# A change to a kernel

A Trainium2 kernel in raw Bass. Each change is traced through the code before it is run; then its result is given, and at the end why.

## The inputs

From the reference program:

~~~python
D_MODEL = 1024
BATCH = 1
SEQ = 256
DEPTH = 2
CHUNK = 64
SB_BLOCK = 128
EPS = 1e-6
GLA_HEADS = 4
GLA_HEAD_K = 64
GLA_HEAD_V = 128
GLA_DK = GLA_HEADS * GLA_HEAD_K
GLA_DV = GLA_HEADS * GLA_HEAD_V
GLA_GATE_RANK = 16
GLA_GATE_NORMALIZER = 16.0
SB_HEADS = 8
SB_HEAD_DIM = 64
SB_D = SB_HEADS * SB_HEAD_DIM
MIX_WIDTH = GLA_DV + SB_D
IN_WIDTH = 2 * GLA_DK + 2 * GLA_DV + GLA_GATE_RANK + 3 * SB_D
CONV_WIDTH = 31
D_FF = -(-8 * D_MODEL // (3 * 256)) * 256
N_EVEN = (DEPTH + 1) // 2
N_ODD = DEPTH // 2
DEPTH_2 = 1
RET_HEADS = 4
RET_QK_DIM = 256
RET_V_DIM = 256
RET_QK = RET_HEADS * RET_QK_DIM
RET_V = RET_HEADS * RET_V_DIM
POOL_WINDOWS = (2, 4, 8, 16)
POOL_GROUPS = 4
POOL_GROUP_DIM = 256
POOL_WIDTH = POOL_GROUPS * POOL_GROUP_DIM
N_BRANCH = 2
IN_WIDTH_2 = 2 * RET_QK + 2 * RET_V + POOL_WIDTH + N_BRANCH * D_MODEL
D_FF_2 = 2816
ROPE_BASE = 10000.0
NORM_EPS = 1e-6
FFN_RES_WEIGHT = 0.5
_drawn_inputs = setup_inputs
def setup_inputs(seed=0):
    out = dict(first_inputs(seed))
    for name, value in second_inputs(seed + 1).items():
        if name != "x":
            out[name + "_2"] = value
    return out
def setup_inputs(seed=0):
    import zlib
    import numpy as np
    out = dict(_drawn_inputs(seed))
    spreads = {}
    factors = {'hy_sb_q_norm': 4.607,
     'hy_sb_k_norm': 5.044,
     'cv_b_pw1': 5.343,
     'cv_ln_b': 5.667,
     'cv_b_pw2': 3.514,
     'norm_ffn1_2': 8.0,
     'norm_mix_2': 5.706,
     'gate_bias_2': 8.0,
     'pool_scale_2': 25.351,
     'norm_ffn2_2': 29.088,
     'norm_final_2': 8.269}
    for name, (base, spread) in spreads.items():
        noise = np.random.default_rng([zlib.crc32(name.encode()), seed]).standard_normal(out[name].shape)
        drawn = base * np.exp(spread * noise) if base else spread * noise
        out[name] = __import__('jax').numpy.asarray(drawn.astype(out[name].dtype))
    for name, factor in factors.items():
        out[name] = (out[name] * factor).astype(out[name].dtype)
    return out
~~~

## The kernel

This version passes the check below. Parts that the changes do not touch are left out, as marked.

~~~python
from contextlib import ExitStack
import concourse.bass as bass
from concourse import mybir
P = 128
D = 1024
T = 256
FC = 11
UC = 2048
R = 4
S = 4
F32 = mybir.dt.float32
F32R = mybir.dt.float32r
ALU = mybir.AluOpType
ACT = mybir.ActivationFunctionType
AXX = mybir.AxisListType.X
EPS = 1e-6
NK = {"ident": 0, "later": 128, "ones": 256, "mask": 384, "rest": 640, "blk": 768}
NKW = 770
PAR = {"mix0": 0, "ffn0": 8, "mix1": 16, "ffn1": 24, "n1": 32, "nm": 40, "n2": 48, "gla": 56, "gq": 57, "gk": 58,
       "b_dw": 59, "ln_g": 67, "ln_b": 75, "pool": 83, "w_dw": 91}
PARW = 91 + 8 * 31
UNITS = {"sq": 2, "sk": 2, "sv": 2, "gqk": 2, "gv": 2, "gr": 2, "hout": 4, "ff0": 33, "pw1": 8, "pw2": 4, "ff1": 33,
         "ffa": 33, "p": 4, "pw": 1, "gp": 8, "q": 4, "k": 4, "v": 4, "gret": 4, "gu": 8, "out2": 4, "ffb": 33}
def build(nc, xin, wst, wg, wg2, cst, par, brow, cosin, rmask, pmat, out):
    NU = wst.shape[0]
    assert NU == sum(UNITS.values())
    with ExitStack() as ctx:
        def sb(name, shape, dt=F32):
            return ctx.enter_context(nc.sbuf_tensor(name, shape, dt))
        class Engine:
            def __init__(self, name):
                self.name, self.items, self.count, self.seen = name, [], 0, {}
                self.sem = ctx.enter_context(nc.semaphore("done_" + name))
            def wait(self, *tokens):
                for tok in tokens:
                    if tok is None:
                        continue
                    if isinstance(tok, list):
                        self.wait(*tok)
                        continue
                    sem, value = tok
                    if self.seen.get(sem.name, 0) < value:
                        self.seen[sem.name] = value
                        self.items.append(lambda e, sem=sem, value=value: e.wait_ge(sem, value))
            def do(self, fn, *tokens, inc=True):
                self.wait(*tokens)
                if not inc:
                    self.items.append(fn)
                    return None
                self.count += 1
                self.items.append(lambda e: fn(e).then_inc(self.sem, 1))
                return self.sem, self.count
        pe, act, dve, pool, sp = Engine("pe"), Engine("act"), Engine("dve"), Engine("pool"), Engine("sp")
# ... lines 54 to 56 left out
        xh = sb("xh", [P, 8, T], F32R)
        xl = sb("xl", [P, 8, T], F32R)
        yh = sb("yh", [P, 8, T], F32R)
        yl = sb("yl", [P, 8, T], F32R)
# ... lines 61 to 63 left out
        st = sb("st", [P, 96])
        sil = sb("sil", [P, 2, T])
        hid = sb("hid", [P, 2, T])
        AR = sb("AR", [P, 14080])
        ps = [ctx.enter_context(nc.psum_tensor(f"ps{i}", [P, 512], F32)) for i in range(8)]
        free = [None] * 8
        def const(name, n=P):
            return kc[:, NK[name]:NK[name] + n]
        def parm(name, k=0, n=1):
            return pr[:, PAR[name] + k:PAR[name] + k + n]
        ident = const("ident")
        slot_sem = [ctx.enter_context(nc.semaphore(f"raw{i}")) for i in range(R)]
        def load(dst, src, *tokens):
            sem = ctx.enter_context(nc.semaphore(f"load{len(sp.items)}"))
            sp.wait(*tokens)
            sp.items.append(lambda e: e.dma_start(dst, src).then_inc(sem, 16))
            return sem, 16
        hi_done, lo_done, unit_done = {}, {}, {}
        loaded = [0]
        split = [0]
        def load_unit():
            v = loaded[0]
            if v < NU and (v < R or v - R in lo_done):
                sp.wait(lo_done.get(v - R))
                sem = slot_sem[v % R]
                sp.items.append(lambda e: e.dma_start(raw[:, v % R, :], wst[v]).then_inc(sem, 16))
                loaded[0] += 1
                return True
            return False
        def pump(most=S):
            while True:
                while load_unit():
# ... lines 96 to 108 left out
        plan, here = {}, [0]
        def later(n, fn):
            plan.setdefault(here[0] + n, []).append(fn)
        def gap():
            for fn in plan.pop(here[0], []):
                fn()
            here[0] += 1
        def gaps_left():
            while plan:
                gap()
        def take(n, ahead=True):
            pump(S if ahead else 1)
            us = list(range(at[0], at[0] + n))
            at[0] += n
            for u in us:
                assert u in lo_done
            return us
        def mm3(o, ah, al, bh, bl, start, stop, skip=False, inc=False):
            pe.do(lambda e: e.matmul(o, ah, bh, start=start, stop=False, skip_group_check=skip), inc=False)
            pe.do(lambda e: e.matmul(o, ah, bl, start=False, stop=False, skip_group_check=skip), inc=False)
            return pe.do(lambda e: e.matmul(o, al, bh, start=False, stop=stop, skip_group_check=skip), inc=inc)
        def mm(o, a, b, start=True, stop=True, skip=False, inc=True, deps=()):
            return pe.do(lambda e: e.matmul(o, a, b, start=start, stop=stop, skip_group_check=skip), *deps, inc=inc)
        def tr(o, i, deps=(), inc=True):
            return pe.do(lambda e: e.transpose(o, i, ident[0:i.shape[0], 0:i.shape[0]]), *deps, inc=inc)
        def A(out_, in_, func, *deps, scale=1.0, bias=0.0, accum=None):
            return act.do(lambda e: e.activation(out_, in_, func, bias=bias, scale=scale, accum_out=accum)
                          if accum is not None else e.activation(out_, in_, func, bias=bias, scale=scale), *deps)
        def tables(name):
            act.do(lambda e: e.preload_act_table_set(name), inc=False)
        def TT(out_, a, b, op, *deps, eng=dve):
            return eng.do(lambda e: e.tensor_tensor(out_, a, b, op), *deps)
        def TS(out_, a, s1, s2, op0, op1, *deps, eng=dve):
            if op1 is None:
                return eng.do(lambda e: e.tensor_scalar(out_, a, s1, None, op0), *deps)
            return eng.do(lambda e: e.tensor_scalar(out_, a, s1, s2, op0, op1), *deps)
        def STT(out_, a, s, b, op0, op1, *deps):
            return dve.do(lambda e: e.scalar_tensor_tensor(out=out_, in0=a, scalar=s, in1=b, op0=op0, op1=op1), *deps)
        def rsqrt(out_, ss, n, *deps):
            a = TS(out_, ss, 1.0 / n, EPS, ALU.mult, ALU.add, *deps)
            return TT(out_, out_, nhalf[:, 0:out_.shape[1]], ALU.pow, a, nhalf_t, eng=pool)
        flip = [0]
        def tbank():
            flip[0] ^= 1
            return 6 + flip[0]
        def xpose_half(src, t, half, dh, dl, gain, ready, *freed):
            b = tbank()
            cols = slice(P * t, P * t + P)
# ... lines 157 to 171 left out
            return d
        def xpose(src, t, dh, dl, gain, ready, *freed):
            return [xpose_half(src, t, half, dh, dl, gain, ready[half], *freed) for half in range(2)]
        nhalf = sb("nhalf", [P, T])
# ... lines 176 to 178 left out
        x_ready = [[None, None], [None, None]]
        x_used = [None]
        y_used = [None]
        h_ready = [[None, None], [None, None]]
# ... lines 183 to 185 left out
        junk_used = [None]
        def norm(t, name):
            x_ready[t] = xpose(h[:, t, :], t, xh, xl, lambda k: parm(name, k), h_ready[t], x_used[0])
            a = A(junk, h[:, t, :], ACT.Square, *h_ready[t], junk_used[0], accum=ss[:, t:t + 1])
            junk_used[0] = a
            rstd_ready[t] = rsqrt(rstd[:, t:t + 1], ss[:, t:t + 1], D, a, rstd_used[t])
        def in_chunk(evac, second=None, banks=(4, 5), lhs=None):
            us = take(2, not second)
            lh, ll, ready = lhs or (xh, xl, x_ready)
            for t in range(2):
                b = banks[t]
                pe.wait(free[b])
                for j, u in enumerate(us):
                    pe.wait(lo_done[u], ready[t][j])
                    for k in range(4):
                        kk = 4 * j + k
                        tok = mm3(ps[b][:, :], lh[:, kk, P * t:P * t + P], ll[:, kk, P * t:P * t + P],
                                  whi[:, u % S, 512 * k:512 * k + 512], wlo[:, u % S, 512 * k:512 * k + 512],
                                  kk == 0, kk == 7, inc=k == 3)
                    if t == 1:
                        unit_done[u] = tok
                    if j == 1:
                        evac(t, b, tok)
                    if second and t == 0 and j == 0:
                        second()
                        pump()
                    gap()
                    if t == 1 and j == 0:
                        pump()
            return tok
        def out_part(u, t, k0, lh, ll, ready, first, last):
# ... lines 217 to 228 left out
            return tok
        def out_unit(k0, lh, ll, ready, first):
            u, = take(1)
            for t in range(2):
                tok = out_part(u, t, k0, lh, ll, ready, first, False)
            return tok
        def out_last(k0s, lh, ll, readies, weight, following):
            us = take(2)
            for n in range(2):
                tok = out_part(us[n], 0, k0s[n], lh, ll, readies[n], False, n == 1)
            residual(0, tok, weight)
            out_part(us[0], 1, k0s[0], lh, ll, readies[0], False, False)
            if following:
                norm(0, following)
            tok = out_part(us[1], 1, k0s[1], lh, ll, readies[1], False, True)
            residual(1, tok, weight)
            return tok
        def residual(t, tok, weight=1.0):
            for half in range(2):
                cols = slice(512 * half, 512 * half + 512)
                b = 2 * t + half
                if weight == 1.0:
                    d = TT(h[:, t, cols], ps[b][:, :], h[:, t, cols], ALU.add, tok, h_ready[t][half])
                else:
                    d = STT(h[:, t, cols], ps[b][:, :], weight, h[:, t, cols], ALU.mult, ALU.add, tok,
                            h_ready[t][half])
                h_ready[t][half] = free[b] = d
        def square_out(lh, ll, ready, following, ks=(0, 2, 4, 6)):
            def r(k):
                return [ready[t][k * len(ready[t]) // 8] for t in range(2)]
            for n in range(2):
                out_unit(ks[n], lh, ll, r(ks[n]), n == 0)
            return out_last(ks[2:], lh, ll, (r(ks[2]), r(ks[3])), 1.0, following)
        def ffn(name, weight, following):
            ht_ready = {}
            hid_read = [None, None]
            sil_read = [None, None]
            down_done = {}
            def evac(j):
                def f(t, b, tok):
                    a = A(sil[:, t, :], ps[b][:, 0:256], ACT.Silu, tok, rstd_ready[t], sil_read[t],
                          scale=rstd[:, t:t + 1])
                    d = STT(hid[:, t, :], ps[b][:, 256:512], rstd[:, t:t + 1], sil[:, t, :], ALU.mult, ALU.mult,
                            a, hid_read[t])
                    free[b] = sil_read[t] = rstd_used[t] = d
                    hid_done[t] = d
                return f
            def turn(j):
                b = tbank()
                for t in range(2):
                    for k in range(2):
                        tok = tr(ps[b][:, 256 * k + P * t:256 * k + P * t + P], hid[:, t, P * k:P * k + P],
                                 (hid_done[t], free[b]), inc=k == 1)
                    hid_read[t] = tok
                k0 = 2 * (j % 4)
                a = A(yh[:, k0:k0 + 2, :], ps[b][:, :].rearrange("p (k c) -> p k c", k=2), ACT.Copy, tok,
                      down_done.get(j - 4), y_used[0])
                d = TT(yl[:, k0:k0 + 2, :], ps[b][:, :].rearrange("p (k c) -> p k c", k=2),
                       yh[:, k0:k0 + 2, :].bitcast(F32), ALU.subtract, a)
                free[b] = ht_ready[j] = d
            def down(j):
                down_done[j] = out_unit(2 * (j % 4), yh, yl, [ht_ready[j]] * 2, j == 0)
            def down(j):
                down_done[j] = out_unit(2 * (j % 4), yh, yl, [ht_ready[j]] * 2, j == 0)
            hid_done = [None, None]
            for j in range(FC):
                if j:
                    later(0, lambda: turn(j - 1))
                x_tok = in_chunk(evac(j), second=(lambda: norm(1, name)) if j == 0 else None)
                if 0 < j < FC - 2:
                    down(j - 1)
            x_used[0] = x_tok
            down(FC - 3)
            turn(FC - 1)
            j = FC - 2
            y_used[0] = out_last([2 * (i % 4) for i in (j, j + 1)], yh, yl, [[ht_ready[i]] * 2 for i in (j, j + 1)],
                                 weight, following)
        def ar(start, *shape):
            n = 1
            for s in shape:
                n *= s
            v = AR[:, start:start + n]
            names = "abcd"[:len(shape)]
            if len(shape) > 1:
                v = v.rearrange(f"p ({' '.join(names)}) -> p {' '.join(names)}",
                                **{c: s for c, s in zip(names, shape)})
            return v
# ... lines 316 to 326 left out
        tok_bg = load(bg, brow["b_gate"])
        while load_unit():
            pass
        for t in range(2):
            h_ready[t] = [tok_x[t], tok_x[t]]
        pe.wait(tok_k)
        dve.wait(tok_p, tok_k)
        act.wait(tok_p, tok_k)
        pool.wait(tok_k)
        gqn = ar(640, 2, 512)
        gvn = ar(1664, 2, 512)
        srn = ar(2688, 2, 512)
        svn = ar(3712, 2, 512)
        sqn = ar(4736, 2, 512)
        sqT = ar(5760, 4, T)
        skT = ar(6784, 4, T)
        tmp = ar(7808, 2, 512)
        mixn = ar(8832, 2, D)
        gqT = ar(10880, 2, T)
        la = ar(11392, 2, T)
        zt = ar(11904, 3, 384)
        wgh = sb("wgh", [P, 256], F32R)
        wgl = sb("wgl", [P, 256], F32R)
        gq8 = st[:, 4:5]
        tables("natural_log_exp_and_others")
        read = {}
        def heads_evac(dst, gain, gain_tok, key):
            def f(t, b, tok):
                a = A(sqn[:, t, :], ps[b][:, :], ACT.Copy, tok, rstd_ready[t], read.get(("sqn", t)),
                      scale=rstd[:, t:t + 1])
                free[b] = a
                q3 = sqn[:, t, :].rearrange("p (h d) -> p h d", h=8)
                t3 = tmp[:, t, :].rearrange("p (h d) -> p h d", h=8)
                s8 = st[:, 8 + 8 * t:16 + 8 * t]
                d = TT(tmp[:, t, :], sqn[:, t, :], sqn[:, t, :], ALU.mult, a, read.get(("tmp", t)))
                d = dve.do(lambda e: e.tensor_reduce(s8, t3, AXX, ALU.add), d)
                d = rsqrt(s8, s8, 64, d)
                d = TT(t3, q3, s8.unsqueeze(2).to_broadcast([P, 8, 64]), ALU.mult, d)
                read[("sqn", t)] = d
                def turned():
                    b2 = tbank()
                    for i in range(4):
                        tk = tr(ps[b2][:, P * i:P * i + P], tmp[:, t, P * i:P * i + P], (d, free[b2]), inc=i == 3)
                    read[("tmp", t)] = tk
                    free[b2] = key[t] = A(dst[:, :, P * t:P * t + P],
                                          ps[b2][:, :].rearrange("p (k c) -> p k c", k=4), ACT.Copy, tk, gain_tok,
                                          scale=gain)
                later(3 if t == 0 else 2, turned)
            return f
        def plain(dst, key, func=ACT.Copy):
            def f(t, b, tok):
                free[b] = key[t] = A(dst[:, t, :], ps[b][:, :], func, tok, rstd_ready[t], scale=rstd[:, t:t + 1])
            return f
        sq_t, sk_t, sv_t, gqk_t, gv_t, gr_t = ([None, None] for _ in range(6))
        norm(0, "mix0")
        pump()
        g_a = act.do(lambda e: e.copy(wgh[:, 0:128], wgr), tok_wg)
        g_d = TT(wgl[:, 0:128], wgr, wgh[:, 0:128].bitcast(F32), ALU.subtract, g_a)
        g_z = [act.do(lambda e, w=w: e.copy(w[:, 128:256], wgr), tok_wg) for w in (wgh, wgl)]
        gq8_t = TS(gq8, parm("gq"), 0.125, None, ALU.mult, None)
        in_chunk(heads_evac(sqT, gq8, gq8_t, sq_t), second=lambda: norm(1, "mix0"))
        in_chunk(heads_evac(skT, parm("gk"), None, sk_t))
        glT = AR[0:16, 13088:13344]
        la2 = la.rearrange("p a b -> p (a b)")
        e1 = ar(7808, 512)
        gl = {}
        def gate_rank():
            b = tbank()
            pe.wait(free[b], g_d, g_z)
            for k in range(8):
                tok = mm3(ps[b][:, 0:256], wgh[:, 16 * k:16 * k + P], wgl[:, 16 * k:16 * k + P], xh[:, k, :],
                          xl[:, k, :], k == 0, k == 7, inc=k == 7)
            free[b] = gl["glT"] = A(glT, ps[b][0:16, 0:256], ACT.Copy, tok, junk_used[0])
        def gate_log():
            b = tbank()
            pe.wait(gl["glT"], tok_wg2, free[b])
            for t in range(2):
                tok = mm(ps[b][:, 256 * t:256 * t + 256], glT[:, P * t:P * t + P], wg2s, inc=t == 1)
            for t in range(2):
                d = STT(la[:, t, :], ps[b][:, 256 * t:256 * t + 256], rstd[:, t:t + 1], bg, ALU.mult, ALU.add, tok,
# ... lines 407 to 429 left out
        def z_scores(i):
            pr0, j = 64 * (i % 2), i // 2
            kT, qT = skT[pr0:pr0 + 64, j, :], sqT[pr0:pr0 + 64, j, :]
            z = ps[0]
            pe.wait(free[0], *sq_t, *sk_t)
            mm(z[:, 0:256], kT[:, 0:128], qT[:, 0:256], inc=False)
            tok = mm(z[:, 256:384], kT[:, 128:256], qT[:, 128:256])
# ... lines 437 to 472 left out
        def turn_q():
            b = tbank()
            for j in range(2):
                for t in range(2):
                    c = 256 * j + P * t
                    tok = tr(ps[b][:, c:c + P], gqn[:, t, P * j:P * j + P], (gqk_t[t], free[b]),
                             inc=j == 1 and t == 1)
            gl["q"] = free[b] = A(gqT, ps[b][:, :].rearrange("p (j c) -> p j c", j=2), ACT.Copy, tok, scale=0.125)
        def keys():
            e3 = e1.rearrange("p (t c) -> p t c", t=2)
            gl["k"] = TT(gqn[:, :, 256:512], gqn[:, :, 256:512], e3, ALU.mult, gl["e"], *gqk_t)
# ... lines 484 to 505 left out
        def queried(n):
            t, c = divmod(n, 2)
            rows = slice(64 * c, 64 * c + 64)
            ob = tbank()
            pe.wait(s_done[n], gl["q"], free[ob])
            for j in range(2):
                o_done[n] = mm(ps[ob][rows, 256 * j:256 * j + 256], gqT[:, j, 64 * n:64 * n + 64],
                               sts[n % 2][:, j, :], inc=j == 1)
            g_done[n] = free[ob] = A(mixn[rows, t, 0:512], ps[ob][rows, :], ACT.Copy, o_done[n])
        gla_out = [None, None]
        def gla_norm(t):
            m = mixn[:, t, 0:512]
            m3 = m.rearrange("p (h d) -> p h d", h=4)
            tp = tmp[:, t, :]
            tp3 = tp.rearrange("p (h d) -> p h d", h=4)
            s4 = st[:, 32 + 4 * t:36 + 4 * t]
            d = TT(tp, m, m, ALU.mult, g_done[2 * t], g_done[2 * t + 1], gl["k"])
            d = dve.do(lambda e: e.tensor_reduce(s4, tp3, AXX, ALU.add), d)
            d = rsqrt(s4, s4, 128, d)
            gla_out[t] = TT(m3, m3, s4.unsqueeze(2).to_broadcast([P, 4, 128]), ALU.mult, d)
        steps = [[] for _ in range(22)]
        first = [2, 3, 5, 7, 8, 10, 12, 13]
        for i in range(8):
            steps[first[i] + 3].append(lambda i=i: z_values(i))
        for i in range(8):
            steps[first[i] + 2].append(lambda i=i: z_between(i))
        for i in range(8):
            steps[first[i]].append(lambda i=i: z_scores(i))
        steps[1].append(gate_rank)
        steps[4].append(gate_log)
        steps[6].append(decays)
        steps[8].append(turn_q)
        steps[9].append(keys)
        for n, (s0, s1) in enumerate(((10, 11), (11, 13), (13, 14), (14, 15))):
            steps[s0].append(lambda n=n: state(n))
            steps[s1].append(lambda n=n: queried(n))
        steps[14].append(lambda: gla_norm(0))
        for n, fns in enumerate(steps):
            for fn in fns:
                later(n, fn)
        in_chunk(plain(svn, sv_t))
        in_chunk(plain(gqn, gqk_t))
        in_chunk(plain(gvn, gv_t))
        x_used[0] = in_chunk(plain(srn, gr_t))
        gla_norm(1)
        gaps_left()
        tables("silu_and_others")
        for t in range(2):
            gr_t[t] = A(srn[:, t, :], srn[:, t, :], ACT.Silu, gr_t[t])
        y_ready = [None, None]
        for t in range(2):
            m = mixn[:, t, 0:512]
            gla_out[t] = TT(m, m, srn[:, t, :], ALU.mult, gla_out[t], gr_t[t])
        for t in range(2):
            y_ready[t] = [xpose_half(mixn[:, t, :], t, 0, yh, yl, lambda k: parm("gla"), gla_out[t], y_used[0]),
                          [sb_ready[0], sb_ready[1]]]
        y_used[0] = square_out(yh, yl, y_ready, "ffn0", (4, 6, 0, 2))
        arena_free = [y_used[0], list(free)]
        ffn("ffn0", 1.0, "mix1")
        ND, NP_ = 5, 3
        bp1 = ar(0, 2048)
        bp2 = ar(2048, 1024)
        t_bp1 = load(bp1, brow["b_pw1"], *arena_free)
        t_bp2 = load(bp2, brow["b_pw2"])
        glu = ar(3072, 2, 512)
        upad = ar(4096, 8, 286)
        cv = ar(6384, 8, T)
        sq = ar(8432, 8, T)
        mu = ar(10480, T)
        dg = ar(10736, 2, P)
        u2 = ar(10992, 2, 256)
        wlow = ar(11504, 31 * NP_)
        wdh = sb("wdh", [P, 31 * NP_], F32R)
        z0 = pool.do(lambda e: e.memset(upad[:, :, 0:30], 0.0), *arena_free)
        gl_read, gl_done, up_t = {}, [None, None], [None] * 8
        cvt = [None] * 8
        wd_a = act.do(lambda e: e.copy(wdh[:, :], parm("w_dw", 31 * ND, 31 * NP_)))
        wd_d = TT(wlow, parm("w_dw", 31 * ND, 31 * NP_), wdh[:, :].bitcast(F32), ALU.subtract, wd_a, *arena_free)
        NDG = 16
        diag_t, diag_used, diag_next = {}, {}, [0]
        def diagonals(most=31 * NP_):
            while diag_next[0] < most and (diag_next[0] < NDG or diag_next[0] - NDG in diag_used):
                n = diag_next[0]
                o = (slice(None), (n % NDG) // 2, slice(P * (n % 2), P * (n % 2) + P))
                diag_next[0] += 1
                f = diag_used.get(n - NDG)
                a = A(yh[o], ident, ACT.Copy, wd_a, f, y_used[0], scale=wdh[:, n:n + 1].bitcast(F32))
                c = TS(yl[o], ident, wlow[:, n:n + 1], 1.0, ALU.mult, ALU.mult, wd_d, f, y_used[0], eng=pool)
                diag_t[n] = [a, c]
        def glu_evac(j):
            def f(t, b, tok):
                ga, gb = glu[:, t, 0:256], glu[:, t, 256:512]
                bias = bp1[:, 512 * j:512 * j + 512]
                d = STT(glu[:, t, :], ps[b][:, :], rstd[:, t:t + 1], bias, ALU.mult, ALU.add, tok, t_bp1,
                        rstd_ready[t])
                free[b] = rstd_used[t] = d
                a = A(gb, gb, ACT.Sigmoid, d)
                gl_done[t] = TT(u2[:, t, :], ga, gb, ALU.mult, a, gl_read.get(t))
            return f
        def glu_turn(j):
            b = tbank()
            for t in range(2):
                for k in range(2):
                    tok = tr(ps[b][:, 256 * k + P * t:256 * k + P * t + P], u2[:, t, P * k:P * k + P],
                             (gl_done[t], free[b]), inc=k == 1)
                gl_read[t] = tok
            a = A(upad[:, 2 * j:2 * j + 2, 30:286], ps[b][:, :].rearrange("p (k c) -> p k c", k=2), ACT.Copy, tok, z0)
            free[b] = up_t[2 * j] = up_t[2 * j + 1] = a
        def taps(c, lo, hi):
            for w in range(lo, hi):
                if w == 0:
                    d = TS(cv[:, c, :], upad[:, c, 0:256], parm("w_dw", 31 * c), parm("b_dw", c), ALU.mult, ALU.add,
                           up_t[c], z0)
                else:
                    d = STT(cv[:, c, :], upad[:, c, w:w + 256], parm("w_dw", 31 * c + w), cv[:, c, :], ALU.mult,
                            ALU.add, cvt[c])
                cvt[c] = d
        todo = [(c, w) for cs in ((0, 1), (2, 3, 4)) for w in range(31) for c in cs]
        def some_taps(n, most):
            while n and todo and todo[0][0] < most and up_t[todo[0][0]]:
                c, w = todo.pop(0)
                taps(c, w, w + 1)
                n -= 1
        for j in range(4):
            later(3, lambda j=j: diagonals(4 * j + 4))
            if j:
                later(0, lambda j=j: glu_turn(j - 1))
                for g in range(4):
                    later(g, lambda j=j: some_taps(3, 2 * j))
            tokc = in_chunk(glu_evac(j), second=(lambda: norm(1, "mix1")) if j == 0 else None)
        x_used[0] = tokc
        glu_turn(3)
        xf = [x[:, :, :].rearrange("p k c -> p (k c)") for x in (xh, xl)]
        uh, ul = (x[:, 0:286 * NP_].rearrange("p (k c) -> p k c", k=NP_) for x in xf)
        uview = upad[:, ND:8, :]
        a = A(uh, uview, ACT.Copy, up_t[7], z0, tokc)
        u_t = TT(ul, uview, uh.bitcast(F32), ALU.subtract, a)
        cb = [ps[4], ps[5], ps[0]]
        cbi = [4, 5, 0]
        for n in range(31 * NP_):
            c, w = divmod(n, 31)
            if w == 0:
                pe.wait(u_t, free[cbi[c]])
            pe.wait(*diag_t[n])
            o = (slice(None), (n % NDG) // 2, slice(P * (n % 2), P * (n % 2) + P))
            diag_used[n] = mm3(cb[c][:, 0:256], yh[o], yl[o], uh[:, c, w:w + 256], ul[:, c, w:w + 256], w == 0,
                               w == 30, inc=True)
            diagonals()
            if n % 2:
                some_taps(4 if n % 4 == 1 else 3, ND)
            if w == 30:
                a = A(cv[:, ND + c, :], cb[c][:, 0:256], ACT.Identity, diag_used[n], bias=parm("b_dw", ND + c))
                free[cbi[c]] = cvt[ND + c] = a
        some_taps(1000, ND)
        y_used[0] = diag_used[31 * NP_ - 1]
        pe.wait(free[1])
        order = [0, 1, 2, 3, 5, 6, 7, 4]
        for n, c in enumerate(order):
            tok = mm(ps[1][:, 0:256], const("ones"), cv[:, c, :], start=n == 0, stop=n == 7, deps=(cvt[c],),
                     inc=n == 7)
        a = A(mu, ps[1][:, 0:256], ACT.Copy, tok, scale=1.0 / D)
        free[1] = a
        mub = mu.unsqueeze(1).to_broadcast([P, 4, T])
        sqd = []
        for half in range(2):
            cs = slice(4 * half, 4 * half + 4)
            d = TT(cv[:, cs, :], cv[:, cs, :], mub, ALU.subtract, a)
            sqd.append(A(sq[:, cs, :], cv[:, cs, :], ACT.Square, d))
        pe.wait(free[2])
        d = TT(sq[:, 0:4, :], sq[:, 0:4, :], sq[:, 4:8, :], ALU.add, *sqd)
        d = TT(sq[:, 0:2, :], sq[:, 0:2, :], sq[:, 2:4, :], ALU.add, d)
        for t in range(2):
            for c in range(2):
                tok = mm(ps[2][:, t:t + 1], sq[:, c, P * t:P * t + P], const("ones", 1), start=c == 0, stop=c == 1,
                         deps=(d,), inc=c == 1)
        d = TS(st[:, 48:50], ps[2][:, 0:2], 1.0 / D, EPS, ALU.mult, ALU.add, tok)
        free[2] = d
        d = TT(st[:, 48:50], st[:, 48:50], nhalf[:, 0:2], ALU.pow, d, eng=pool)
        for t in range(2):
            d1 = TS(dg[:, t, :], ident, st[:, 48 + t:49 + t], 1.0, ALU.mult, ALU.mult, d)
        pe.wait(free[3])
        tok = mm(ps[3][:, 0:256], const("ones"), dg.rearrange("p t c -> p (t c)"), deps=(d1,))
        rsb = ps[3][:, 0:256].unsqueeze(1).to_broadcast([P, 2, T])
        scaled = [slice(2 * g, 2 * g + 2) for g in range(4)]
        done, acts = [], []
        for g in range(5):
            if g < 4:
                cs = scaled[g]
                d = TT(cv[:, cs, :], cv[:, cs, :], rsb, ALU.mult, tok)
                free[3] = d
                for c in (2 * g, 2 * g + 1):
                    a = A(cv[:, c, :], cv[:, c, :], ACT.Silu, d, scale=parm("ln_g", c), bias=parm("ln_b", c))
                acts.append(A(yh[:, cs, :], cv[:, cs, :], ACT.Copy, a, y_used[0]))
            if g:
                cs = scaled[g - 1]
                done.append(TT(yl[:, cs, :], cv[:, cs, :], yh[:, cs, :].bitcast(F32), ALU.subtract, acts[g - 1],
                               y_used[0]))
        for t in range(2):
            for half in range(2):
                cols = slice(512 * half, 512 * half + 512)
                h_ready[t][half] = TT(h[:, t, cols], h[:, t, cols], bp2[:, cols], ALU.add, h_ready[t][half], t_bp2,
                                      x_ready[t], junk_used[0])
        y_used[0] = square_out(yh, yl, [done, done], "ffn1")
        arena_free = [y_used[0], list(free)]
        ffn("ffn1", 1.0, "n1")
        ffn("n1", 0.5, "nm")
        gb = ar(0, 2048)
        cosn = ar(2048, 2, 2, 128)
        rm = ar(2560, 4, 384)
        pm = ar(4096, 4, 384)
        t_gb = load(gb, brow["gate_bias"], *arena_free)
        t_cs = load(cosn.rearrange("p a b c -> p (a b c)"), cosin)
        t_rm = load(rm.rearrange("p a b -> p (a b)"), rmask)
        t_pm = load(pm.rearrange("p a b -> p (a b)"), pmat)
        merged = ar(5632, 2, D)
        qT = ar(7680, 4, T)
        kT = ar(8704, 4, T)
        sig0 = ar(7680, 2, D)
        vn = ar(9728, 2, 1024)
        pn = ar(9728, 2, 1024)
        ro = ar(11776, 2, 512)
        sc = [ar(12800, 384), ar(13696, 384)]
        gt = ar(13184, 512)
        rtmp = ar(13184, 256)
        p_t = [[None, None], [None, None]]
        def p_evac(j):
            def f(t, b, tok):
                free[b] = p_t[j][t] = A(pn[:, t, 512 * j:512 * j + 512], ps[b][:, :], ACT.Copy, tok, rstd_ready[t],
                                        scale=rstd[:, t:t + 1])
            return f
        pl_ready, pn_read = {}, [None]
        def pooled(g):
            b = tbank()
            pe.wait(free[b], *p_t[g // 2], t_pm)
            for c in (2 * g, 2 * g + 1):
                o = 256 * (c % 2)
                cols = slice(P * c, P * c + P)
                mm(ps[b][:, o:o + 256], pn[:, 0, cols], pm[:, g, 0:256], start=c % 2 == 0, stop=False, skip=True,
                   inc=False)
                tok = mm(ps[b][:, o + 128:o + 256], pn[:, 1, cols], pm[:, g, 256:384], start=False, stop=True,
                         skip=True)
            src = ps[b][:, :].rearrange("p (k c) -> p k c", k=2)
            a = A(yh[:, 2 * g:2 * g + 2, :], src, ACT.Copy, tok, y_used[0])
            d = TT(yl[:, 2 * g:2 * g + 2, :], src, yh[:, 2 * g:2 * g + 2, :].bitcast(F32), ALU.subtract, a)
            free[b] = pl_ready[g] = d
            pn_read[0] = tok
        sg_t = {}
        def gate_evac(which, j, dst, *freed):
            def f(t, b, tok):
                g_ = dst[:, t, 512 * j:512 * j + 512]
                d = STT(g_, ps[b][:, :], rstd[:, t:t + 1], gb[:, 1024 * which + 512 * j:1024 * which + 512 * j + 512],
                        ALU.mult, ALU.add, tok, rstd_ready[t], t_gb, *freed)
                free[b] = rstd_used[t] = d
                sg_t[(which, j, t)] = A(g_, g_, ACT.Sigmoid, d)
            return f
        mg_t = {}
        def pool_evac(j):
            def f(t, b, tok):
                m = merged[:, t, 512 * j:512 * j + 512]
                free[b] = mg_t[(j, t)] = TT(m, ps[b][:, :], m, ALU.mult, tok, sg_t[(1, j, t)])
            return f
        def merge_evac(j):
            def f(t, b, tok):
                m = merged[:, t, 512 * j:512 * j + 512]
                s_ = sig0[:, t, 512 * j:512 * j + 512]
                d = free[b] = TT(s_, ps[b][:, :], s_, ALU.mult, tok, sg_t[(0, j, t)])
                mg_t[(j, t)] = TT(m, m, s_, ALU.add, d, mg_t[(j, t)])
            return f
# ... lines 774 to 805 left out
        def v_evac(j):
            def f(t, b, tok):
                free[b] = v_t[j][t] = A(vn[:, t, 512 * j:512 * j + 512], ps[b][:, :], ACT.Copy, tok, rstd_ready[t],
                                        pn_read[0], scale=rstd[:, t:t + 1])
            return f
# ... lines 811 to 826 left out
                def turned():
                    b2 = tbank()
                    for i in range(4):
                        tk = tr(ps[b2][:, P * i:P * i + P], ro[:, t, P * i:P * i + P], (d, free[b2]), inc=i == 3)
                    ro_read[t] = tk
                    free[b2] = ready[t] = A(dst[:, :, P * t:P * t + P],
                                            ps[b2][:, :].rearrange("p (k c) -> p k c", k=4), ACT.Copy, tk,
                                            tr_read[0])
# ... lines 835 to 838 left out
        def ret_scores(i, q_r, k_r):
            hh = 2 * (i % 2)
            sb_ = i % 2
            pe.wait(free[sb_], *q_r, *k_r)
            for c in range(2):
                mm(ps[sb_][:, 0:256], kT[:, hh + c, 0:128], qT[:, hh + c, :], start=c == 0, stop=c == 1, inc=False)
            for c in range(2):
                tok = mm(ps[sb_][:, 256:384], kT[:, hh + c, 128:256], qT[:, hh + c, 128:256], start=c == 0,
                         stop=c == 1, inc=c == 1)
            tr_read[0] = tok
            d = TT(sc[sb_], ps[sb_][:, 0:384], rm[:, i, :], ALU.mult, tok, t_rm, pv_t.get(i - 2))
            free[sb_] = sc_t[i] = d
        def ret_values(i):
            vc = slice(256 * i, 256 * i + 256)
            s_ = sc[i % 2]
            pe.wait(sc_t[i], free[2], free[3], *v_t[i // 2])
            c0 = 256 * (i % 2)
            mm(ps[2][:, c0:c0 + 256], s_[:, 0:128], vn[:, 0, vc], inc=False)
            mm(ps[3][:, c0:c0 + 256], s_[:, 128:256], vn[:, 0, vc], start=True, stop=False, inc=False)
            pv_t[i] = mm(ps[3][:, c0:c0 + 256], s_[:, 256:384], vn[:, 1, vc], start=False, stop=True)
# ... lines 859 to 873 left out
        def gret_evac(j):
            def f(t, b, tok):
                a = A(gt, ps[b][:, :], ACT.Silu, tok, rstd_ready[t], gt_read[0], rt_read[0], scale=rstd[:, t:t + 1])
                free[b] = a
                v_ = vn[:, t, 512 * j:512 * j + 512]
                gt_read[0] = gs_t[(j, t)] = TT(v_, v_, gt, ALU.mult, a, ret_t[(j, t)])
            return f
        def ret_turn(t, half):
            y_ready[t][half] = xpose_half(vn[:, t, :], t, half, yh, yl, lambda k: None, gs_t[(half, t)], y_used[0])
        in_chunk(v_evac(0))
        in_chunk(pool_evac(0), banks=(0, 1), lhs=(yh, yl, pool_r))
        y_used[0] = in_chunk(pool_evac(1), banks=(0, 1), lhs=(yh, yl, pool_r))
# ... lines 886 to 906 left out
        z_ready = [[None, None], [None, None]]
        def merged_turn(t, half):
            z_ready[t][half] = xpose_half(merged[:, t, :], t, half, xh, xl, lambda k: None, mg_t[(half, t)],
                                          x_used[0])
        later(1, lambda: merged_turn(0, 0))
        later(2, lambda: merged_turn(1, 0))
        y_used[0] = in_chunk(merge_evac(1), banks=(0, 1), lhs=(yh, yl, y_ready))
# ... lines 914 to 927 left out
        tok = out_part(us[1], 1, 6, xh, xl, zr1, False, True)
# ... lines 929 to 937 left out
        for t in range(2):
# ... lines 939 to 942 left out
            sem = ctx.enter_context(nc.semaphore(f"stored{t}"))
            sp.wait(d)
            sp.items.append(lambda e, t=t, sem=sem: e.dma_start(out[t], res[:, t, :]).then_inc(sem, 16))
            stores.append((sem, 16))
        sp.wait(*stores)
# ... lines 948 to 950 left out
        def _(e):
            for f in sp.items:
                f(e)
        @block.tensor
        def _(e):
            for f in pe.items:
                f(e)
        @block.scalar
        def _(e):
            for f in act.items:
                f(e)
        @block.vector
        def _(e):
            for f in dve.items:
                f(e)
        @block.gpsimd
        def _(e):
            for f in pool.items:
                f(e)
# ... lines 970 to 979 left out
    half = 128
    inv = (np.float32(10000.0) ** (-np.arange(half, dtype=np.float32) / np.float32(half))).astype(np.float32)
    ang = np.arange(256, dtype=np.float32)[:, None] * inv[None, :]
    cs = np.stack([np.cos(ang), np.sin(ang)], axis=1).astype(np.float32)
# ... lines 984 to 998 left out
def units_in(w):
    n = w.shape[1] // 512
    return w.reshape(2, 4, 128, n, 512).transpose(3, 0, 2, 1, 4).reshape(2 * n, 128, 2048)
def units_out(w):
    n = w.shape[0] // 256
    return w.reshape(n, 2, 128, 1024).transpose(0, 2, 1, 3).reshape(n, 128, 2048)
def units_ffn(wg, wu, wd):
    import numpy as np
    pair = np.stack([wg.reshape(1024, FC, 256), wu.reshape(1024, FC, 256)], axis=2).reshape(1024, FC * 512)
    a, b = units_in(pair), units_out(wd)
    seq = [a[0], a[1]]
    for j in range(1, FC - 2):
        seq += [a[2 * j], a[2 * j + 1], b[j - 1]]
    return seq + [*a[2 * FC - 4:], *b[FC - 3:]]
def layout(i):
# ... lines 1014 to 1047 left out
    seq += units_ffn(f2[:, :2816], f2[:, 2816:], i["ffn2_w_out_2"][0])
    def cols(x):
        return x.reshape(-1, 128).T
    def twice(x):
        return np.concatenate([x, x]).reshape(128, 1)
# ... lines 1053 to 1058 left out
    def rows(x):
        return np.broadcast_to(x.reshape(1, -1), (128, x.size))
# ... lines 1061 to 1068 left out
def kernel(**inputs):
# ... lines 1070 to 1075 left out
    for name, a in laid.items():
        a = np.ascontiguousarray(a)
        arrays["in_" + name] = a
        aps[name] = nc.dram_tensor("in_" + name, a.shape, mybir.dt.from_np(a.dtype), kind="ExternalInput").ap()
    out = nc.dram_tensor("out_0", (2, 128, 1024), F32, kind="ExternalOutput").ap()
# ... lines 1081 to 1086 left out
~~~

## The check

Each version is built for the chip and then run in the instruction-level simulator with its race detector on. The run must end, and the outputs must be finite and agree with the reference within bounds. A version can fail by a data race, a semaphore race, a deadlock, NaN or inf, wrong values, a read of memory that it has not written, or a refusal by the build. The simulator fills memory that was never written with NaN and refuses most reads of bytes that still belong to an earlier tile.

## Change 1, to the kernel above

~~~diff
--- before.py
+++ after.py
@@ -288,8 +288,6 @@
                 free[b] = ht_ready[j] = d
             def down(j):
                 down_done[j] = out_unit(2 * (j % 4), yh, yl, [ht_ready[j]] * 2, j == 0)
-            def down(j):
-                down_done[j] = out_unit(2 * (j % 4), yh, yl, [ht_ready[j]] * 2, j == 0)
             hid_done = [None, None]
             for j in range(FC):
                 if j:
@@ -345,8 +343,8 @@
         gqT = ar(10880, 2, T)
         la = ar(11392, 2, T)
         zt = ar(11904, 3, 384)
-        wgh = sb("wgh", [P, 256], F32R)
-        wgl = sb("wgl", [P, 256], F32R)
+        two = sb("two", [P, 2, 286], F32R)
+        wgh, wgl = two[:, 0, 0:256], two[:, 1, 0:256]
         gq8 = st[:, 4:5]
         tables("natural_log_exp_and_others")
         read = {}
@@ -562,7 +560,8 @@
         y_used[0] = square_out(yh, yl, y_ready, "ffn0", (4, 6, 0, 2))
         arena_free = [y_used[0], list(free)]
         ffn("ffn0", 1.0, "mix1")
-        ND, NP_ = 5, 3
+        VT, MT = (0, 1, 2, 3, 7), (4, 5, 6)
+        ND, NP_ = MT[0], len(MT)
         bp1 = ar(0, 2048)
         bp2 = ar(2048, 1024)
         t_bp1 = load(bp1, brow["b_pw1"], *arena_free)
@@ -573,11 +572,11 @@
         sq = ar(8432, 8, T)
         mu = ar(10480, T)
         dg = ar(10736, 2, P)
-        u2 = ar(10992, 2, 256)
-        wlow = ar(11504, 31 * NP_)
+        u2 = ar(10992, 2, 2, 256)
+        wlow = ar(12016, 31 * NP_)
         wdh = sb("wdh", [P, 31 * NP_], F32R)
         z0 = pool.do(lambda e: e.memset(upad[:, :, 0:30], 0.0), *arena_free)
-        gl_read, gl_done, up_t = {}, [None, None], [None] * 8
+        gl_read, gl_done, up_t = {}, {}, [None] * 8
         cvt = [None] * 8
         wd_a = act.do(lambda e: e.copy(wdh[:, :], parm("w_dw", 31 * ND, 31 * NP_)))
         wd_d = TT(wlow, parm("w_dw", 31 * ND, 31 * NP_), wdh[:, :].bitcast(F32), ALU.subtract, wd_a, *arena_free)
@@ -600,112 +599,128 @@
                         rstd_ready[t])
                 free[b] = rstd_used[t] = d
                 a = A(gb, gb, ACT.Sigmoid, d)
-                gl_done[t] = TT(u2[:, t, :], ga, gb, ALU.mult, a, gl_read.get(t))
+                gl_done[j, t] = TT(u2[:, j % 2, t, :], ga, gb, ALU.mult, a, gl_read.get((j - 2, t)))
             return f
         def glu_turn(j):
             b = tbank()
             for t in range(2):
                 for k in range(2):
-                    tok = tr(ps[b][:, 256 * k + P * t:256 * k + P * t + P], u2[:, t, P * k:P * k + P],
-                             (gl_done[t], free[b]), inc=k == 1)
-                gl_read[t] = tok
+                    tok = tr(ps[b][:, 256 * k + P * t:256 * k + P * t + P], u2[:, j % 2, t, P * k:P * k + P],
+                             (gl_done[j, t], free[b]), inc=k == 1)
+                gl_read[j, t] = tok
             a = A(upad[:, 2 * j:2 * j + 2, 30:286], ps[b][:, :].rearrange("p (k c) -> p k c", k=2), ACT.Copy, tok, z0)
             free[b] = up_t[2 * j] = up_t[2 * j + 1] = a
-        def taps(c, lo, hi):
+        def taps(c, lo, hi, *deps):
             for w in range(lo, hi):
                 if w == 0:
                     d = TS(cv[:, c, :], upad[:, c, 0:256], parm("w_dw", 31 * c), parm("b_dw", c), ALU.mult, ALU.add,
                            up_t[c], z0)
                 else:
                     d = STT(cv[:, c, :], upad[:, c, w:w + 256], parm("w_dw", 31 * c + w), cv[:, c, :], ALU.mult,
-                            ALU.add, cvt[c])
+                            ALU.add, cvt[c], *deps)
                 cvt[c] = d
-        todo = [(c, w) for cs in ((0, 1), (2, 3, 4)) for w in range(31) for c in cs]
-        def some_taps(n, most):
-            while n and todo and todo[0][0] < most and up_t[todo[0][0]]:
-                c, w = todo.pop(0)
-                taps(c, w, w + 1)
-                n -= 1
+        todo = ([((0, 1), w) for w in range(31)] + [((2, 3), w) for w in range(16)]
+                + [((2, 3, 7), w) for w in range(16, 31)] + [((7,), w) for w in range(15, 31)])
+        def some_taps(n):
+            while n > 0 and todo and all(up_t[c] for c in todo[0][0]):
+                cs, w = todo.pop(0)
+                before = [cvt[c] for c in cs]
+                for c in cs:
+                    v = w - 16 if c == 7 and len(cs) == 3 else w
+                    taps(c, v, v + 1, *before)
+                    n -= 1
+        u_parts = [(two[:, 0, :], two[:, 1, :])] + [tuple(
+            x[:, 0:3, :].rearrange("p k c -> p (k c)")[:, 286 * n:286 * n + 286] for x in (xh, xl)) for n in range(2)]
+        u_t = [None] * NP_
+        def parts(n, *freed):
+            hi, lo = u_parts[n]
+            a = A(hi, upad[:, MT[n], :], ACT.Copy, up_t[MT[n]], z0, *freed)
+            u_t[n] = TT(lo, upad[:, MT[n], :], hi.bitcast(F32), ALU.subtract, a)
         for j in range(4):
             later(3, lambda j=j: diagonals(4 * j + 4))
             if j:
-                later(0, lambda j=j: glu_turn(j - 1))
+                later(2, lambda j=j: glu_turn(j - 1))
+                if j == 3:
+                    later(2, lambda: parts(0))
                 for g in range(4):
-                    later(g, lambda j=j: some_taps(3, 2 * j))
+                    later(g, lambda: some_taps(3))
             tokc = in_chunk(glu_evac(j), second=(lambda: norm(1, "mix1")) if j == 0 else None)
+            if j == 0:
+                for t in range(2):
+                    for half in range(2):
+                        cols = slice(512 * half, 512 * half + 512)
+                        h_ready[t][half] = TT(h[:, t, cols], h[:, t, cols], bp2[:, cols], ALU.add, h_ready[t][half],
+                                              t_bp2, x_ready[t], junk_used[0], eng=pool)
         x_used[0] = tokc
-        glu_turn(3)
-        xf = [x[:, :, :].rearrange("p k c -> p (k c)") for x in (xh, xl)]
-        uh, ul = (x[:, 0:286 * NP_].rearrange("p (k c) -> p k c", k=NP_) for x in xf)
-        uview = upad[:, ND:8, :]
-        a = A(uh, uview, ACT.Copy, up_t[7], z0, tokc)
-        u_t = TT(ul, uview, uh.bitcast(F32), ALU.subtract, a)
-        cb = [ps[4], ps[5], ps[0]]
+        parts(1, tokc)
         cbi = [4, 5, 0]
         for n in range(31 * NP_):
             c, w = divmod(n, 31)
+            b = cbi[c]
             if w == 0:
-                pe.wait(u_t, free[cbi[c]])
+                pe.wait(u_t[c], free[b])
             pe.wait(*diag_t[n])
             o = (slice(None), (n % NDG) // 2, slice(P * (n % 2), P * (n % 2) + P))
-            diag_used[n] = mm3(cb[c][:, 0:256], yh[o], yl[o], uh[:, c, w:w + 256], ul[:, c, w:w + 256], w == 0,
-                               w == 30, inc=True)
+            u_h, u_l = (x[:, w:w + 256] for x in u_parts[c])
+            diag_used[n] = mm3(ps[b][:, 0:256], yh[o], yl[o], u_h, u_l, w == 0, w == 30, inc=True)
             diagonals()
+            if n == 9:
+                glu_turn(3)
+                parts(2, tokc)
             if n % 2:
-                some_taps(4 if n % 4 == 1 else 3, ND)
+                some_taps(3)
             if w == 30:
-                a = A(cv[:, ND + c, :], cb[c][:, 0:256], ACT.Identity, diag_used[n], bias=parm("b_dw", ND + c))
-                free[cbi[c]] = cvt[ND + c] = a
-        some_taps(1000, ND)
+                a = A(cv[:, ND + c, :], ps[b][:, 0:256], ACT.Identity, diag_used[n], bias=parm("b_dw", ND + c))
+                free[b] = cvt[ND + c] = a
+        some_taps(1000)
+        assert not todo
         y_used[0] = diag_used[31 * NP_ - 1]
-        pe.wait(free[1])
-        order = [0, 1, 2, 3, 5, 6, 7, 4]
-        for n, c in enumerate(order):
-            tok = mm(ps[1][:, 0:256], const("ones"), cv[:, c, :], start=n == 0, stop=n == 7, deps=(cvt[c],),
-                     inc=n == 7)
-        a = A(mu, ps[1][:, 0:256], ACT.Copy, tok, scale=1.0 / D)
-        free[1] = a
-        mub = mu.unsqueeze(1).to_broadcast([P, 4, T])
-        sqd = []
-        for half in range(2):
-            cs = slice(4 * half, 4 * half + 4)
-            d = TT(cv[:, cs, :], cv[:, cs, :], mub, ALU.subtract, a)
-            sqd.append(A(sq[:, cs, :], cv[:, cs, :], ACT.Square, d))
-        pe.wait(free[2])
-        d = TT(sq[:, 0:4, :], sq[:, 0:4, :], sq[:, 4:8, :], ALU.add, *sqd)
-        d = TT(sq[:, 0:2, :], sq[:, 0:2, :], sq[:, 2:4, :], ALU.add, d)
+        def tcols(t):
+            return slice(P * t, P * t + P)
+        pe.wait(free[1], free[2])
+        sum_t, sub_t, sq_t, dg_t, rs_t = [None] * 2, [None] * 2, [None] * 2, [None] * 2, [None] * 2
+        order = [0, 1, 4, 5, 2, 3, 6, 7]
         for t in range(2):
+            for n, c in enumerate(order):
+                sum_t[t] = mm(ps[1 + t][:, 0:P], const("ones"), cv[:, c, tcols(t)], start=n == 0, stop=n == 7,
+                              deps=(cvt[c],), inc=n == 7)
+        for t in range(2):
+            mub = mu[:, tcols(t)].unsqueeze(1).to_broadcast([P, 4, P])
+            a = free[1 + t] = A(mu[:, tcols(t)], ps[1 + t][:, 0:P], ACT.Copy, sum_t[t], scale=1.0 / D)
+            sqd = []
+            for half in range(2):
+                v = cv[:, 4 * half:4 * half + 4, tcols(t)]
+                d = TT(v, v, mub, ALU.subtract, a)
+                sqd.append(A(sq[:, 4 * half:4 * half + 4, tcols(t)], v, ACT.Square, d))
+            sub_t[t], sq_t[t] = d, sqd
+        for t in range(2):
+            d = TT(sq[:, 0:4, tcols(t)], sq[:, 0:4, tcols(t)], sq[:, 4:8, tcols(t)], ALU.add, *sq_t[t])
+            d = TT(sq[:, 0:2, tcols(t)], sq[:, 0:2, tcols(t)], sq[:, 2:4, tcols(t)], ALU.add, d)
             for c in range(2):
-                tok = mm(ps[2][:, t:t + 1], sq[:, c, P * t:P * t + P], const("ones", 1), start=c == 0, stop=c == 1,
-                         deps=(d,), inc=c == 1)
-        d = TS(st[:, 48:50], ps[2][:, 0:2], 1.0 / D, EPS, ALU.mult, ALU.add, tok)
-        free[2] = d
-        d = TT(st[:, 48:50], st[:, 48:50], nhalf[:, 0:2], ALU.pow, d, eng=pool)
+                tok = mm(ps[6 + t][:, 0:1], sq[:, c, tcols(t)], const("ones", 1), start=c == 0, stop=c == 1,
+                         deps=(d, free[6 + t]), inc=c == 1)
+            d = TS(st[:, 48 + t:49 + t], ps[6 + t][:, 0:1], 1.0 / D, EPS, ALU.mult, ALU.add, tok)
+            free[6 + t] = d
+            d = TT(st[:, 48 + t:49 + t], st[:, 48 + t:49 + t], nhalf[:, 0:1], ALU.pow, d, eng=pool)
+            dg_t[t] = TS(dg[:, t, :], ident, st[:, 48 + t:49 + t], 1.0, ALU.mult, ALU.mult, d)
+            rs_t[t] = mm(ps[4 + t][:, 0:P], const("ones"), dg[:, t, :], deps=(dg_t[t], free[4 + t]))
+        done = [[], []]
         for t in range(2):
-            d1 = TS(dg[:, t, :], ident, st[:, 48 + t:49 + t], 1.0, ALU.mult, ALU.mult, d)
-        pe.wait(free[3])
-        tok = mm(ps[3][:, 0:256], const("ones"), dg.rearrange("p t c -> p (t c)"), deps=(d1,))
-        rsb = ps[3][:, 0:256].unsqueeze(1).to_broadcast([P, 2, T])
-        scaled = [slice(2 * g, 2 * g + 2) for g in range(4)]
-        done, acts = [], []
-        for g in range(5):
-            if g < 4:
-                cs = scaled[g]
-                d = TT(cv[:, cs, :], cv[:, cs, :], rsb, ALU.mult, tok)
-                free[3] = d
-                for c in (2 * g, 2 * g + 1):
-                    a = A(cv[:, c, :], cv[:, c, :], ACT.Silu, d, scale=parm("ln_g", c), bias=parm("ln_b", c))
-                acts.append(A(yh[:, cs, :], cv[:, cs, :], ACT.Copy, a, y_used[0]))
-            if g:
-                cs = scaled[g - 1]
-                done.append(TT(yl[:, cs, :], cv[:, cs, :], yh[:, cs, :].bitcast(F32), ALU.subtract, acts[g - 1],
-                               y_used[0]))
-        for t in range(2):
-            for half in range(2):
-                cols = slice(512 * half, 512 * half + 512)
-                h_ready[t][half] = TT(h[:, t, cols], h[:, t, cols], bp2[:, cols], ALU.add, h_ready[t][half], t_bp2,
-                                      x_ready[t], junk_used[0])
-        y_used[0] = square_out(yh, yl, [done, done], "ffn1")
+            rsb = ps[4 + t][:, 0:P].unsqueeze(1).to_broadcast([P, 4, P])
+            acts = []
+            for g in range(2):
+                v = cv[:, 4 * g:4 * g + 4, tcols(t)]
+                d = TT(v, v, rsb, ALU.mult, rs_t[t])
+                free[4 + t] = d
+                for c in range(4 * g, 4 * g + 4):
+                    a = A(cv[:, c, tcols(t)], cv[:, c, tcols(t)], ACT.Silu, d, scale=parm("ln_g", c),
+                          bias=parm("ln_b", c))
+                    if c % 2:
+                        w = (slice(None), slice(c - 1, c + 1), tcols(t))
+                        acts.append((w, A(yh[w], cv[w], ACT.Copy, a, y_used[0])))
+            for w, a in acts:
+                done[t].append(TT(yl[w], cv[w], yh[w].bitcast(F32), ALU.subtract, a, y_used[0]))
+        y_used[0] = square_out(yh, yl, done, "ffn1")
         arena_free = [y_used[0], list(free)]
         ffn("ffn1", 1.0, "n1")
         ffn("n1", 0.5, "nm")
~~~

### Trace

1. Diff in order.
- One of two identical `def down(j)` goes.
- `wgh`, `wgl` become views of `two` [128,2,286].
- `MT=(4,5,6)`, so `ND` is 4; `VT` is only a name.
- `u2` gets a ring of two; `wlow` moves to 12016.
- `gl_done`, `gl_read` are keyed by (j, t).
- `todo`, `taps`, `some_taps` are rewritten; `parts` splits padded channels into `two`, `xh`, `xl`.
- `glu_turn` moves to gap 2, and `glu_turn(3)` to n==9.
- The `bp2` add moves to Pool after chunk 0.
- The layer norm runs per t on banks 1/2 (sums), 6/7 (squares) and 4/5 (scale).
- `done` becomes per t.

2. `down`: both bodies read the same, so one remains with the same meaning. `sq_t` is rebound late; its closure reader `z_scores` ran before `gaps_left()` returned, so it is untouched.

3. Space. `two` takes 2*286*4 = 2288 bytes where 2048 stood, growth 240. The total cannot be formed, because lines 54-56 and 61-63 are left out. In `AR`, `u2` is 10992 to 12016 and `wlow` 12016 to 12109, below 14080. Neighbours `dg` (10736 to 10992) and `mu` (10480 to 10736) touch nothing. The place of `junk` is unseen; `glT` at 13088 waits for `junk_used[0]`, far above 12109.

4. Views as operands. `gate_rank` reads `wgh[:, 16 * k:16 * k + P]`; k=7 gives 112 to 240, inside 256. Columns 0:128 come from `g_a`/`g_d` and 128:256 from `g_z`, so every byte read is written. Columns 256:286 are first read after `parts(0)` writes all 286.

5. Does `parts(0)` overwrite `two` under a reader? It runs at chunk 3, gap 2, registered after `glu_turn(2)`. ACT waits `up_t[4]`, whose copy waited for chunk-2 transposes on PE, issued long after `gate_rank`. PE matmuls complete in program order (TensorE page of the Trainium skill), so the gate reads are over. DVE writes `lo` after `a`, so it inherits that order.

6. `u2` ring. Chunk 0 fills slot 0 and chunk 1 slot 1. `glu_turn(0)` at chunk 1, gap 2 reads slot 0 after `gl_done[0, t]`. Chunk 2's evac rewrites slot 0 with `gl_read.get((0, t))`, already set. Chunk 3 waits for `(1, t)`, set in chunk 2, gap 2. `glu_turn(3)` reads slot 1 with nothing to overwrite it. The single `glu` row is rewritten by DVE behind a DVE multiply that waited for the sigmoid, and the next STT waits on a PE token only. Is the multiply's read finished? It is a write after read within one DVE stream, and between the two the other `t`'s evac runs: its sigmoid waits for its own STT, issued after the multiply, and the next DVE multiply waits for that sigmoid, so DVE knows the read finished. The diff leaves the `glu` operands of this pair alone.

7. The Pool add of `bp2`. It reads `h`, `bp2` and writes `h`. It follows `in_chunk(glu_evac(0))`, inside which `norm(1, "mix1")` ran, so `x_ready[0]` and `x_ready[1]` are both current: the PE reads of `h` are done. `junk_used[0]` is the later ACT square, which covers the earlier one. `t_bp2` is waited for directly. The next consumer, `residual`, waits for `h_ready[t][half]`, now the Pool token. The later `gb` load over `bp2` waits for `arena_free`, whose `free` entries come from those residuals. All operands are SBUF, legal for GpSimd.

8. Taps. `todo` gives channels 0,1 w 0..30; channels 2,3 w 0..30; channel 7 gets v = 0..14 from w = 16..30, then 15..30: 31 taps. At chunk 1, gap 0 `up_t[0]` is None and nothing is issued; at gap 2 `glu_turn(0)` precedes it. With n=3, two pairs go out, leaving n=-1. For w=1, channel 0 waits for both tokens in `before`; channel 1's wait is then satisfied by `seen`, since one counter on an in-order engine covers lower values. At w=16 channel 7 has `cvt` None and takes the TS branch with `up_t[7]`, `z0`. The triple entries hold until `up_t[7]` exists. `some_taps(1000)` exceeds the 155 taps in all, so the assert holds.

9. Convolution. `wdh` holds rows for channels 4,5,6, index 31*c+w, matching `divmod(n, 31)`. `u_parts[1]` is columns 0:286 and `u_parts[2]` 286:572 of a 768-wide view. Last read: w=30, columns 30:286. `parts(1, tokc)` follows the last chunk's PE reads. At n=9 `parts(2, tokc)` has `up_t[6]` from `glu_turn(3)`, and n=62 waits for `u_t[2]`. The transposes at n=9 sit inside an open group in bank 4 but write bank 6 or 7, so a start clears no bit in bank 4.

10. Deadlock? Every printed wait names a token already generated: `diag_t[n]` comes from earlier `diagonals()`, with 16 ahead after chunk 3, and n=16 needs `diag_used[0]`. `diagonals()` at n=9 asks for `diag_used[9]`, which PE issues before the transposes. The order stays acyclic.

11. Statistics. Sums for t=0 go to bank 1 and t=1 to bank 2, after `free[1], free[2]` and all `cvt`. DVE subtracts in t=0 columns while PE may read t=1 columns: disjoint bytes. `a` follows the ACT writes of channels 4 to 6. Squares go to `ps[6 + t]` after `free[6 + t]`, which covers `glu_turn(3)`'s copy; the TS read becomes the new `free`. Bank 4+t waits for `free[4 + t]`, the convolution's evacuation. No two engines share a bank unordered here.

12. Does `st` race? DVE writes column 48+t, Pool's pow waits `d`, and the `dg` TS waits for Pool. `nhalf[:, 0:1]` matches [128,1]. `rsb` is the only PSUM input of its multiply, so the one-PSUM-input rule of the PSUM page holds.

13. Outputs. For c=1, Copy into `yh[w]` waits the Silu of c=1, later than c=0 on ACT. It also waits for `y_used[0]`, the last diagonal read; `yl[w]` waits for that Copy and inherits it. `done[t]` has 4 entries; `r(k)` picks 0,1,2,3 for k=0,2,4,6, in channel-pair order. `free[3]` is no longer renewed, and nothing writes bank 3 here. `out_part` is partly left out; its `ready` and bank inputs keep the old form.

14. Refilling `xh` by `norm(0, "ffn1")` names `x_used[0]`, still `tokc`, while the convolution read `xh` later. ACT's write waits for a transpose issued after the convolution on PE, which closes it.

15. Forecast: no fault is found. The riskiest access is Pool's early write of `h`, closed by `t_bp2, x_ready[t], junk_used[0], eng=pool` and the `h_ready` handoff. What remains open is the unformed SBUF total with 240 more bytes, and the unseen bodies. The version is expected to pass.

Verdict before the run: it passes the check (chance of passing: 87 in 100).

### Result

The version passed the check.

## Why change 1 passed

A near version failed with a data race:

~~~text
PsumBankConflict: PSUM bank conflict (core 0): Activation READ(ps1) and the earlier PE WRITE(ps1) both use PSUM bank 1, partitions 0-31, and nothing orders them: the earlier instruction is PE instruction #1903 and engine Activation is only synchronized with PE instructions through #1895.
Prior Instruction I-2684 :  PE Matmult out=[dt.float32@ps1_set+128:[[512, 128], [1, 128]]] in=[dt.float32@AR_set+8304:[[14080, 128], [1, 128]], dt.float32@kc_set+256:[[770, 128], [1, 128]]] start_tensor_calc=False stop_tensor_calc=True tile_size=(128, 128) tile_position=(0, 0)  update:S[done_pe]++1
[cut]
~~~

From that version to this one:

~~~diff
--- before.py
+++ after.py
@@ -678,14 +678,14 @@
         def tcols(t):
             return slice(P * t, P * t + P)
-        pe.wait(free[1])
+        pe.wait(free[1], free[2])
         sum_t, sub_t, sq_t, dg_t, rs_t = [None] * 2, [None] * 2, [None] * 2, [None] * 2, [None] * 2
         order = [0, 1, 4, 5, 2, 3, 6, 7]
         for t in range(2):
             for n, c in enumerate(order):
-                sum_t[t] = mm(ps[1][:, tcols(t)], const("ones"), cv[:, c, tcols(t)], start=n == 0, stop=n == 7,
+                sum_t[t] = mm(ps[1 + t][:, 0:P], const("ones"), cv[:, c, tcols(t)], start=n == 0, stop=n == 7,
                               deps=(cvt[c],), inc=n == 7)
         for t in range(2):
             mub = mu[:, tcols(t)].unsqueeze(1).to_broadcast([P, 4, P])
-            a = A(mu[:, tcols(t)], ps[1][:, tcols(t)], ACT.Copy, sum_t[t], scale=1.0 / D)
+            a = free[1 + t] = A(mu[:, tcols(t)], ps[1 + t][:, 0:P], ACT.Copy, sum_t[t], scale=1.0 / D)
             sqd = []
             for half in range(2):
@@ -694,5 +694,4 @@
                 sqd.append(A(sq[:, 4 * half:4 * half + 4, tcols(t)], v, ACT.Square, d))
             sub_t[t], sq_t[t] = d, sqd
-        free[1] = a
         for t in range(2):
             d = TT(sq[:, 0:4, tcols(t)], sq[:, 0:4, tcols(t)], sq[:, 4:8, tcols(t)], ALU.add, *sq_t[t])
~~~

The place most easily broken is the pair of per-`t` sums. PE issues eight matmuls for t=0 and at once eight for t=1, while ACT may copy the t=0 sum after `sum_t[0]` alone. The line that keeps this right is `sum_t[t] = mm(ps[1 + t][:, 0:P], ...)`: t=0 is in bank 1 and t=1 in bank 2, so the copy of `ps[1]` meets no later PE write. `pe.wait(free[1], free[2])` covers the earlier users of both banks.

The near version wrote both sums to `ps[1][:, tcols(t)]` under `pe.wait(free[1])`. Its message names Activation READ(ps1) against PE #1903, with Activation synchronized only through #1895. The gap is eight, the length of the second sum. The output `ps1_set+128` is the t=1 half, and the input `AR_set+8304` is `cv` channel 7, columns from 128 (6384 + 1792 + 128), the last in `order`. So the write is the final t=1 matmul.

The columns are disjoint, yet the message counts by bank and partitions. The Trainium skill's PSUM page gives the same rule: two engines on one bank and quadrant at once collide, disjoint columns included. By that page the near version's overlap would be a hazard on trn2 too; not run there.

The trace in hindsight. The forecast was right. Step 11 decided it: sums in banks 1 and 2, squares in 6 and 7, scales in 4 and 5, each after its `free` entry. It did not point out that t=0's copy overlaps t=1's matmuls, which is why the two banks matter.

Step 7 is false in "The later `gb` load over `bp2`". `gb` is `ar(0, 2048)`, words 0 to 2048, over `bp1`; `bp2` is words 2048 to 3072, overlaid by `cosn` (2048 to 2560) and `rm` (2560 to 4096), whose loads follow the `gb` load on SP behind `arena_free`. The order claimed still holds.

Steps 13 and 14 lean on the left-out `out_part` and `xpose_half`. The pass settles the SBUF total that step 3 left open.

To carry over. When a reduction is split into halves so that one half is evacuated while TensorE still computes the other, check that the halves are in different PSUM banks, since disjoint columns of one bank and quadrant still collide.
